# A change to a kernel

A Trainium2 kernel in Tile. Each change is traced through the code before it is run; then its result is given, and at the end why.

## The inputs

From the reference program:

~~~python
D_MODEL = 1024
BATCH = 1
SEQ = 256
DEPTH = 2
D_MIX = D_MODEL
S5_WIDTH = D_MIX // 4
S5_GROUP = 16
S5_NGROUPS = S5_WIDTH // S5_GROUP
S5_STATE = 64
SSD_WIDTH = (3 * D_MIX) // 8
SSD_HEADDIM = 64
SSD_HEADS = SSD_WIDTH // SSD_HEADDIM
SSD_NGROUPS = 2
SSD_STATE = 128
SSD_CHUNK = 128
GDN_WIDTH = D_MIX - S5_WIDTH - SSD_WIDTH
GDN_HEADDIM = 64
GDN_HEADS = GDN_WIDTH // GDN_HEADDIM
GDN_CHUNK = 64
CONV_K = 4
D_FF = 3584
N_EXPERTS = 8
TOP_K = 2
N_DENSE = (DEPTH + 1) // 2
N_MOE = DEPTH // 2
EPS = 1e-6
SSD_CONV_DIM = SSD_WIDTH + 2 * SSD_NGROUPS * SSD_STATE
GDN_CONV_DIM = 3 * GDN_WIDTH
IN_SIZES = (S5_WIDTH, SSD_WIDTH, SSD_CONV_DIM, SSD_HEADS, GDN_CONV_DIM, GDN_WIDTH, GDN_HEADS, GDN_HEADS)
D_IN_PROJ = sum(IN_SIZES)
IN_SPLITS = tuple(sum(IN_SIZES[:i + 1]) for i in range(len(IN_SIZES) - 1))
kernel_name = "hymba_s5_ssd_gdn_moe_trunk"
_first_inputs = setup_inputs
_narrow_inputs = setup_inputs
~~~

The reference program's inputs, by name, type and shape:

~~~text
x: float32 [1, 256, 1024]
norm_mix: float32 [2, 1024]
w_in: float32 [2, 1024, 3090]
w_out: float32 [2, 1024, 1024]
s5_a_re: float32 [2, 16, 64]
s5_a_im: float32 [2, 16, 64]
s5_b_re: float32 [2, 16, 64, 16]
s5_b_im: float32 [2, 16, 64, 16]
s5_c_re: float32 [2, 16, 16, 64]
s5_c_im: float32 [2, 16, 16, 64]
s5_d: float32 [2, 16, 16]
s5_log_step: float32 [2, 16]
s5_w_glu: float32 [2, 256, 256]
s5_norm: float32 [2, 256]
ssd_conv_w: float32 [2, 4, 896]
ssd_conv_b: float32 [2, 896]
ssd_dt_bias: float32 [2, 6]
ssd_a_log: float32 [2, 6]
ssd_d: float32 [2, 6]
ssd_norm: float32 [2, 384]
gdn_conv_w: float32 [2, 4, 1152]
gdn_a_log: float32 [2, 6]
gdn_dt_bias: float32 [2, 6]
gdn_norm: float32 [2, 64]
norm_ffn: float32 [2, 1024]
ff_w_gate: float32 [1, 1024, 3584]
ff_w_up: float32 [1, 1024, 3584]
ff_w_down: float32 [1, 3584, 1024]
moe_router: float32 [1, 1024, 8]
moe_w_gate: float32 [1, 8, 1024, 3584]
moe_w_up: float32 [1, 8, 1024, 3584]
moe_w_down: float32 [1, 8, 3584, 1024]
norm_final: float32 [1024]
~~~

## The kernel

This version passes the check below. Parts that the changes do not touch are left out, as marked.

~~~python
import math
from contextlib import ExitStack, contextmanager
import concourse.bass as bass
import concourse.tile as tile
from concourse import mybir
from concourse._compat import with_exitstack
F32 = mybir.dt.float32
F32R = mybir.dt.float32r
BF = mybir.dt.bfloat16
I32 = mybir.dt.int32
U8 = mybir.dt.uint8
AF = mybir.ActivationFunctionType
OP = mybir.AluOpType
AX = mybir.AxisListType
EPS = 1e-6
D = 1024
S = 256
# ... lines 18 to 35 left out
def tile_hymba_trunk(ctx: ExitStack, tc: tile.TileContext, p: dict, out: bass.AP):
    nc = tc.nc
    const = ctx.enter_context(tc.tile_pool(name="const", bufs=1))
# ... lines 39 to 41 left out
    cur = {}
    class act:
        @staticmethod
        def tile(shape, dt, **kw):
            return cur['p'].tile(shape, dt, **kw)
# ... lines 47 to 54 left out
    def using(pool):
        old = cur['p']
        cur['p'] = pool
        yield
        cur['p'] = old
    @contextmanager
    def stage_pool(name, words, bufs, side="left"):
# ... lines 62 to 68 left out
    V, A, G, T = nc.vector, nc.scalar, nc.gpsimd, nc.tensor
    def ps(tag, name, shape=(128, 512), dt=F32):
        return psum.tile(list(shape), dt, tag=tag, name=name, bufs={"P": 2, "S": 2, "G": 4}[tag])
    col_i = act.tile([128, 128], I32, name="col_i")
    G.iota(col_i, pattern=[[1, 128]], base=0, channel_multiplier=0)
    row_i = act.tile([128, 128], I32, name="row_i")
    G.iota(row_i, pattern=[[0, 128]], base=0, channel_multiplier=1)
    ident = const.tile([128, 128], F32, name="ident")
    V.tensor_tensor(out=ident, in0=col_i, in1=row_i, op=OP.is_equal)
# ... lines 78 to 81 left out
    V.tensor_tensor(out=up_inc, in0=col_i, in1=row_i, op=OP.is_ge)
    lo_str = const.tile([128, 128], F32, name="lo_str")
    V.tensor_tensor(out=lo_str, in0=col_i, in1=row_i, op=OP.is_lt)
    neg_bf = const.tile([128, 128], BF, name="neg_bf")
    V.tensor_scalar(out=neg_bf, in0=lo_str, scalar1=-1e30, scalar2=None, op0=OP.mult)
    iota_f = const.tile([128, 128], F32, name="iota_f")
    V.tensor_scalar(out=iota_f, in0=col_i, scalar1=1, scalar2=None, op0=OP.add)
# ... lines 89 to 95 left out
    V.tensor_tensor(out=xr_i, in0=col_i, in1=row_i, op=OP.bitwise_xor)
    up_str = act.tile([128, 128], I32, name="up_str")
    V.tensor_tensor(out=up_str, in0=col_i, in1=row_i, op=OP.is_gt)
# ... lines 99 to 103 left out
        V.tensor_scalar(out=t_i, in0=xr_i, scalar1=lv, scalar2=None, op0=OP.logical_shift_right)
        V.tensor_scalar(out=t_i, in0=t_i, scalar1=1, scalar2=None, op0=OP.is_equal)
        V.tensor_tensor(out=m, in0=t_i, in1=up_str, op=OP.mult)
        lmask[b] = m
    X = const.tile([128, 2, D], F32, name="X")
# ... lines 109 to 146 left out
        V.tensor_scalar(out=half2, in0=par2[:, :72], scalar1=0.5, scalar2=None, op0=OP.mult)
        columns(rows1, par1[:, 32:114], 82)
        V.tensor_scalar(out=half1[:, 32:112], in0=par1[:, 32:112], scalar1=0.5, scalar2=None, op0=OP.mult)
        V.tensor_scalar(out=half1[:, 112:114], in0=par1[:, 112:114], scalar1=4.0, scalar2=None, op0=OP.mult)
        V.tensor_tensor(out=wr, in0=wr, in1=bc(par1[:, 24:32], NE), op=OP.mult)
# ... lines 152 to 158 left out
    def load(src, k, n, more=None, parts=1):
        slot = cur['ring'][cur['pos'] % len(cur['ring'])]
# ... lines 161 to 172 left out
    def stage(src, on=V):
# ... lines 174 to 182 left out
        A.activation(out=h, in_=src, func=AF.Copy)
        on.tensor_tensor(out=l, in0=src, in1=h.bitcast(F32), op=OP.subtract)
# ... lines 185 to 187 left out
        T.matmul(o, lhsT=lh, rhs=rh, start=start, stop=False)
        T.matmul(o, lhsT=lh, rhs=rl, start=False, stop=False)
        T.matmul(o, lhsT=ll, rhs=rh, start=False, stop=stop)
# ... lines 191 to 193 left out
        V.tensor_scalar(out=y.bitcast(I32), in0=a.bitcast(I32), scalar1=-0.5, scalar2=float(0x5f3759df),
                        op0=OP.mult, op1=OP.add)
        for _ in range(3):
# ... lines 197 to 200 left out
    def exact_exp(o, x, t, q):
        MG = 12582912.0
        V.tensor_scalar(out=t, in0=x, scalar1=1.0 / math.log(2.0), scalar2=MG, op0=OP.mult, op1=OP.add)
        V.tensor_scalar(out=t, in0=t, scalar1=-MG, scalar2=-126.0, op0=OP.add, op1=OP.max)
        V.tensor_scalar(out=t, in0=t, scalar1=127.0, scalar2=None, op0=OP.min)
        c1 = 0.693359375
        V.scalar_tensor_tensor(out=q, in0=t, scalar=-c1, in1=x, op0=OP.mult, op1=OP.add)
        V.scalar_tensor_tensor(out=q, in0=t, scalar=c1 - math.log(2.0), in1=q, op0=OP.mult, op1=OP.add)
        V.tensor_scalar(out=q, in0=q, scalar1=-0.36, scalar2=0.36, op0=OP.max, op1=OP.min)
        V.tensor_scalar(out=o, in0=q, scalar1=1.0 / 40320, scalar2=None, op0=OP.mult)
        for c in (5040, 720, 120, 24, 6, 2, 1):
            V.scalar_tensor_tensor(out=o, in0=o, scalar=1.0 / c, in1=q, op0=OP.add, op1=OP.mult)
        V.tensor_scalar(out=t.bitcast(I32), in0=t, scalar1=127.0, scalar2=2.0 ** 23, op0=OP.add, op1=OP.mult)
        V.scalar_tensor_tensor(out=o, in0=o, scalar=1.0, in1=t, op0=OP.add, op1=OP.mult)
# ... lines 215 to 217 left out
            j = act.tile([128, 512], F32, name="sqj", bufs=1)
            A.activation(out=j, in_=X[:, n, f * 512:f * 512 + 512], func=AF.Square, accum_out=ss[:, f:f + 1])
        a = act.tile([128, 1], F32, name=f"ms{n}")
        V.tensor_tensor(out=a, in0=ss[:, 0:1], in1=ss[:, 1:2], op=OP.add)
        V.tensor_scalar(out=a, in0=a, scalar1=1.0 / D, scalar2=EPS, op0=OP.mult, op1=OP.add)
# ... lines 223 to 227 left out
                j = act.tile([128, 512], F32, name="sqj", bufs=1)
                A.activation(out=j, in_=X[:, n, f * 512:f * 512 + 512], func=AF.Square, accum_out=ss[:, n, f:f + 1])
        a = (pool or act).tile([128, 2], F32, name="msr")
        V.tensor_tensor(out=a, in0=ss[:, :, 0], in1=ss[:, :, 1], op=OP.add)
        V.tensor_scalar(out=a, in0=a, scalar1=1.0 / D, scalar2=EPS, op0=OP.mult, op1=OP.add)
        return a, rsqrt(a, [128, 2], "xr", pool)
    def along(r, pool):
        pb = ps("G", "prb")
# ... lines 236 to 238 left out
        A.activation(out=rB, in_=pb[:, 0:S], func=AF.Copy)
# ... lines 240 to 251 left out
                pt = ps("G", "pthT")
# ... lines 253 to 276 left out
    def s5_small():
# ... lines 278 to 281 left out
        are, aim = par3[:, 0:16], par3[:, 16:32]
# ... lines 283 to 288 left out
        V.tensor_tensor(out=ang, in0=aim, in1=stp, op=OP.mult)
        MG = 12582912.0
        V.tensor_scalar(out=tmp, in0=ang, scalar1=1.0 / (2 * math.pi), scalar2=MG, op0=OP.mult, op1=OP.add)
        V.tensor_scalar(out=tmp, in0=tmp, scalar1=-MG, scalar2=None, op0=OP.add)
        c1 = 6.28125
        c2 = 0.0019350051879882812
# ... lines 295 to 298 left out
        V.tensor_scalar(out=ang, in0=ang, scalar1=PI_, scalar2=-PI_, op0=OP.min, op1=OP.max)
        V.scalar_tensor_tensor(out=tmp2, in0=ang, scalar=-1.0, in1=ang, op0=OP.mult, op1=OP.max)
        V.tensor_scalar(out=tmp2, in0=tmp2, scalar1=-1.0, scalar2=math.pi / 2, op0=OP.mult, op1=OP.add)
        A.activation(out=sn, in_=ang, func=AF.Sin)
        A.activation(out=cs, in_=tmp2, func=AF.Sin)
        ex = t16("ex")
        V.tensor_tensor(out=ex, in0=are, in1=stp, op=OP.mult)
        exact_exp(mag, ex, t16("ext"), t16("exq"))
        V.tensor_tensor(out=s5m4, in0=mag, in1=mag, op=OP.mult)
        V.tensor_tensor(out=s5m4, in0=s5m4, in1=s5m4, op=OP.mult)
        V.memset(s5pre[:, 0, :], 1.0)
        V.memset(s5pim[:, 0, :], 0.0)
        V.tensor_tensor(out=s5pre[:, 1, :], in0=mag, in1=cs, op=OP.mult)
        V.tensor_tensor(out=s5pim[:, 1, :], in0=mag, in1=sn, op=OP.mult)
        V.tensor_tensor(out=den, in0=are, in1=are, op=OP.mult)
        V.tensor_tensor(out=tmp, in0=aim, in1=aim, op=OP.mult)
        V.tensor_tensor(out=den, in0=den, in1=tmp, op=OP.add)
        V.reciprocal(out=den, in_=den)
        fre, fim = s5f[:, 0, :], s5f[:, 1, :]
        V.scalar_tensor_tensor(out=fre, in0=s5pre[:, 1, :], scalar=-1.0, in1=are, op0=OP.add, op1=OP.mult)
        V.tensor_tensor(out=tmp, in0=s5pim[:, 1, :], in1=aim, op=OP.mult)
        V.tensor_tensor(out=fre, in0=fre, in1=tmp, op=OP.add)
        V.tensor_tensor(out=fre, in0=fre, in1=den, op=OP.mult)
# ... lines 322 to 340 left out
        prev = (cs, sn)
        for k in range(1, 8):
# ... lines 343 to 350 left out
            prev = (c, s)
    def s5_prep(l, keep, ET, EB, EC, tag="S"):
# ... lines 353 to 364 left out
        rs = keep.tile([128, 8, 64], F32, name="rs")
# ... lines 366 to 419 left out
        for q in range(2):
            for g in range(2):
                r_ = slice(64 * g, 64 * g + 64)
                A.activation(out=cm[r_, q, :, 1:5, 16 * g:16 * g + 16], in_=cd[r_, q], func=AF.Copy)
                A.activation(out=cm[r_, q, :, 0, 16 * g:16 * g + 16], in_=cT[r_, q], func=AF.Copy,
                             scale=1.0 if q == 0 else -1.0)
# ... lines 426 to 445 left out
    def conv(src, rB, wcols, bias, dst, half=True):
# ... lines 447 to 449 left out
        acc = act.tile([128, S], F32, name="cacc", tag="cacc", bufs=2)
# ... lines 451 to 474 left out
    def proj_tok(src, hT, n_cols, tag, more=None):
        pts = [ps(tag, f"ptok{n}") for n in range(2)]
        for k4 in range(2):
            raw = load(src[512 * k4:512 * k4 + 512, :], 4, n_cols,
                       None if more is None else more[512 * k4:512 * k4 + 512, :])
            for k2 in range(2):
                w3 = stage(raw[:, 2 * k2:2 * k2 + 2, :])
                for n in range(2):
                    for kk in range(2):
                        k = 4 * k4 + 2 * k2 + kk
                        mm3(pts[n][:, :n_cols], tuple(h[:, k, n * 128:n * 128 + 128] for h in hT),
                            tuple(w[:, kk, :] for w in w3), k == 0, k == 7)
        return pts
    @contextmanager
    def s5scope(l):
# ... lines 490 to 492 left out
        with scope(f"s5w{l}", "right") as keep:
            with scope("s5p", "right"):
                *_, w = s5_prep(l, keep, *[{'G': G, 'V': V}[x] for x in S5E])
# ... lines 496 to 503 left out
    def layer_mix(l, pm):
# ... lines 505 to 538 left out
        mark('gate', l)
# ... lines 540 to 542 left out
        for n in range(2):
# ... lines 544 to 546 left out
            A.activation(out=beta[:, n, :], in_=ptz[n][:, 384:390], func=AF.Tanh, scale=rhal[n])
            thz = act.tile([128, 384], F32, name="thz", tag="tz", bufs=1)
            A.activation(out=thz, in_=ptz[n][:, 0:384], func=AF.Tanh, scale=rhal[n])
# ... lines 550 to 554 left out
        for q in range(5):
            wdth = 256 if q < 4 else 128
            raw = load(win[:, C_QKV + 256 * q:C_QKV + 256 * q + wdth], 8, wdth)
            pp = ps("G", "pqkv")
            proj_ch(raw, hT, pp)
            for c in range(wdth // 128):
                ch = 2 * q + c
                conv(pp[:, c * 256:c * 256 + 256], rB, gcols(ch), None, qkv_dst[ch], not SIL[l])
# ... lines 563 to 569 left out
        A.activation(out=e_, in_=e_, func=AF.Exp, scale=-1.0)
# ... lines 571 to 623 left out
        with scope("late", "right"):
# ... lines 625 to 744 left out
            def gdn_out(n):
# ... lines 746 to 751 left out
                V.tensor_reduce(out=mo, in_=tq, axis=AX.X, op=OP.add)
# ... lines 753 to 763 left out
                A.activation(out=mh, in_=v3, func=AF.Identity, scale=half1[:, 112 + l:113 + l])
# ... lines 765 to 810 left out
            with using(pm):
# ... lines 812 to 819 left out
                for c0, wdth, ch0 in ((C_B, 256, 3), (C_C, 256, 5), (C_XS, 256, 0), (C_XS + 256, 128, 2)):
                    raw = load(win[:, c0:c0 + wdth], 8, wdth)
                    pp = ps("P", "pxbc")
                    proj_ch(raw, hT, pp)
                    for c in range(wdth // 128):
                        ch = ch0 + c
                        conv(pp[:, c * 256:c * 256 + 256], rB, scols(ch), half1[:, 88 + l * 7 + ch:89 + l * 7 + ch], dst[ch])
# ... lines 827 to 829 left out
                for n in range(2):
                    tz = act.tile([128, 384], F32, name="tz", tag="tz", bufs=1)
                    A.activation(out=tz, in_=ptz[n][:, 0:384], func=AF.Tanh, scale=rhal[n])
                    V.scalar_tensor_tensor(out=zs_[:, n, :], in0=tz, scalar=1.0, in1=ptz[n][:, 0:384], op0=OP.add, op1=OP.mult)
            with using(pm):
                hscope.__exit__(None, None, None)
            mark('s5p', l)
            with s5scope(l) as s5w:
                mark('s5c', l)
                with scope("s5x", "right") if l == 0 else using(x5):
                    UV = act.tile([128, 8, 64], F32, name="UV", tag="UV")
                    puv = ps("S", "puv")
                    for b in range(4):
                        for i in range(4):
                            T.matmul(puv.rearrange("p (c i j) -> p c i j", c=2, i=4)[32 * b:32 * b + 32, :, i, :],
                                     lhsT=ident[:, 32 * i:32 * i + 32], rhs=UC[:, :, b, :], start=True, stop=True,
                                     tile_position=(0, 32 * b))
# ... lines 847 to 851 left out
                    rc, rs_ = (s5w[x].rearrange("p t j -> p (t j)") for x in ('rc', 'rs'))
# ... lines 853 to 889 left out
                    A.activation(out=y2, in_=y2, func=AF.Tanh, scale=math.sqrt(2.0 / math.pi))
# ... lines 891 to 894 left out
                    for i in range(4):
                        for b in range(4):
                            T.matmul(pyc.rearrange("p (c b j) -> p c b j", c=2, b=4)[32 * i:32 * i + 32, :, b, :],
                                     lhsT=ident[:, 32 * b:32 * b + 32], rhs=g2[:, i::4, :], start=True, stop=True,
                                     tile_position=(0, 32 * i))
# ... lines 900 to 907 left out
                    A.activation(out=tg, in_=pgl, func=AF.Tanh, scale=0.25)
# ... lines 909 to 940 left out
            with scope("ssd"):
                xdt = [act.tile([128, 6, 64], F32, name=f"xdt{n}") for n in range(2)]
                xD = [act.tile([128, 6, 64], F32, name=f"xD{n}") for n in range(2)]
                for n in range(2):
                    px = ps("P", "px")
                    for j in range(3):
                        T.transpose(px[:, j * 128:j * 128 + 128], xT[:, j, n * 128:n * 128 + 128], ident)
                    px3 = px[:, 0:384].rearrange("p (h d) -> p h d", h=6)
# ... lines 949 to 986 left out
                ms = act.tile([128, 4], F32, name="ms")
                for n in range(2):
# ... lines 989 to 1002 left out
                    V.tensor_reduce(out=ms[:, 2 * n:2 * n + 2], in_=tq.rearrange("p (g h) d -> p g (h d)", g=2), axis=AX.X, op=OP.add)
                if raw_x:
                    ge = act.tile([128, 2], F32, name="ge")
                    V.tensor_scalar(out=ge, in0=xa, scalar1=4 * EPS, scalar2=None, op0=OP.mult)
                    V.scalar_tensor_tensor(out=ms.rearrange("p (n g) -> p n g", n=2), in0=ms.rearrange("p (n g) -> p n g", n=2),
                                           scalar=1.0 / 192, in1=bc(ge, 2), op0=OP.mult, op1=OP.add)
                else:
                    V.tensor_scalar(out=ms, in0=ms, scalar1=1.0 / 192, scalar2=4 * EPS, op0=OP.mult, op1=OP.add)
                fs = rsqrt(ms, [128, 4], "fs")
                for n in range(2):
# ... lines 1013 to 1017 left out
                    for j in range(3):
# ... lines 1019 to 1021 left out
                        A.activation(out=mh, in_=src, func=AF.Identity, scale=wc)
# ... lines 1023 to 1029 left out
        accs = [[ps("SP"[n], f"acc{n}{f}") for f in range(2)] for n in range(2)]
        staged = {}
        seq = tuple(range(8))
        raw = {}
        for i, k in enumerate(seq):
            if k not in raw:
                two = k + 1 < 8 and i + 1 < 8 and seq[i + 1] == k + 1
                r = load(wo[128 * k:128 * k + (256 if two else 128), :], 2 if two else 1, 1024)
                for j in range(1 + two):
                    raw[k + j] = r[:, j:j + 1, :]
            staged[k] = stage(raw[k])
            if i < 5:
                order = [(k, n, f) for n in range(2) for f in range(2)]
            elif i == 7:
                order = [(kk, n, f) for n in range(2) for f in range(2) for kk in seq[5:]] if FF[0] else \
                    [(kk, n, f) for n in range(2) for kk in seq[5:] for f in range(2)]
            else:
                continue
            for kk, n, f in order:
                mx = (m5h[:, kk], m5l[:, kk]) if kk < 2 else [(mixs if kk < 5 else mixg)[:, q, (kk - 2) % 3] for q in range(2)]
                mm3(accs[n][f], tuple(m[:, n * 128:n * 128 + 128] for m in mx),
                    tuple(w[:, 0, f * 512:f * 512 + 512] for w in staged[kk]), kk == seq[0], kk == seq[7])
        mark('xadd', l)
        for n in range(2):
            for f in range(2):
                xs = X[:, n, f * 512:f * 512 + 512]
                V.tensor_tensor(out=xs, in0=xs, in1=accs[n][f], op=OP.add)
        mark(None, l)
    def ffn_dense(hT, pt, beside):
        wg, wu, wd = p['ff_w_gate'][0], p['ff_w_up'][0], p['ff_w_down'][0]
        accs = [[ps("PS"[n], f"acc{n}{f}") for f in range(2)] for n in range(2)]
        for m in range(7):
            gh = act.tile([128, 4, S], F32R, name="gh", bufs=2)
            glo = act.tile([128, 4, S], F32R, name="glo", bufs=2)
            for hf in range(2):
                pg, pu = ps("G", "pfg"), ps("G", "pfu")
                pgu = [(pp, load(w[:, m * 512 + hf * 256:m * 512 + hf * 256 + 256], 8, 256)) for pp, w in ((pg, wg), (pu, wu))]
                if FF[2] and m + hf == 0:
                    w3s = [stage(w, on=on) for (_, w), on in zip(pgu, ({0: (V, V), 1: (V, G), 2: (G, G), 3: (G, V)}[FF[3]]))]
                    for q, c, kh in ((0, 0, 0), (1, 0, 0), (0, 0, 1), (0, 1, 0), (0, 1, 1), (1, 0, 1), (1, 1, 0), (1, 1, 1)):
                        for k in range(4 * kh, 4 * kh + 4):
                            mm3(pgu[q][0][:, 256 * c:256 * c + 256], tuple(w[:, k, c * 128:c * 128 + 128] for w in w3s[q]),
                                tuple(h[:, k, :] for h in hT), k == 0, k == 7)
                else:
                    for pp, w in pgu:
                        proj_ch(w, hT, pp)
                if m + hf == 0:
                    with tc.high_priority(offset=FF[5]):
                        with using(pt):
                            _, r = rows_rstd()
# ... lines 1080 to 1085 left out
                hh = gh[:, hf * 2:hf * 2 + 2, :].rearrange("p c s -> p (c s)")
                hl = glo[:, hf * 2:hf * 2 + 2, :].rearrange("p c s -> p (c s)")
# ... lines 1088 to 1092 left out
            for c2 in range(2):
                w3.append(stage(load(wd[m * 512 + c2 * 256:m * 512 + c2 * 256 + 256, :], 2, 1024)))
                if m < 6:
                    order = [(c2 * 2 + cc, n, f) for cc in range(2) for n in range(2) for f in range(2)]
                elif FF[1]:
                    order = [(c, n, f) for n in range(2) for f in range(2) for c in range(4)] if c2 else ()
                else:
                    order = [(c, n, f) for n in range(2) for c in range(4) for f in range(2)] if c2 else ()
# ... lines 1101 to 1104 left out
        for n in range(2):
            for f in range(2):
                xs = X[:, n, f * 512:f * 512 + 512]
                V.scalar_tensor_tensor(out=xs, in0=accs[n][f], scalar=r[:, n:n + 1], in1=xs, op0=OP.mult, op1=OP.add)
    def route(cw, rk, cnt, r):
        caps = act.tile([1, 8], F32, name="caps")
        G.memset(caps, 16.0)
        for e in range(NE):
            if len(GROUPS[e]) > 1:
                G.memset(caps[:, e:e + 1], float(sum(n for _, n in GROUPS[e])))
# ... lines 1115 to 1117 left out
        for n in range(2):
            xT = act.tile([128, 2, 4, 128], F32, name="xT", bufs=2)
            for k4 in range(2):
                pt = ps("G", "ptxT")
                for kk in range(4):
                    k = k4 * 4 + kk
                    T.transpose(pt[:, kk * 128:kk * 128 + 128], X[:, n, k * 128:k * 128 + 128], ident)
                o = xT[:, k4].rearrange("p k s -> p (k s)")
                if k4:
# ... lines 1127 to 1131 left out
        with ExitStack() as st:
            if MO:
                st.enter_context(tc.issue_after(la.ins)), st.enter_context(tc.issue_after(lv.ins))
            _, rr = rows_rstd()
# ... lines 1136 to 1148 left out
        V.tensor_reduce(out=ng, in_=gt, axis=AX.X, op=OP.add)
# ... lines 1150 to 1160 left out
        def rest():
# ... lines 1162 to 1167 left out
            V.tensor_reduce(out=cnt[:, 8:9], in_=over, axis=AX.X, op=OP.max)
# ... lines 1169 to 1175 left out
            V.tensor_reduce(out=den, in_=cw, axis=AX.X, op=OP.add)
            V.reciprocal(out=den, in_=den)
            V.tensor_tensor(out=den, in0=den, in1=r, op=OP.mult)
            V.tensor_tensor(out=cw, in0=cw, in1=bc(den, 8), op=OP.mult)
        return rest
    FEW = 32
# ... lines 1182 to 1191 stand in the diff
        c_ = sum(PLACE[k_][1] for k_ in PLACE)
        for e_, f_ in batch_:
            PLACE[e_, f_] = (sum(v_[1] for v_ in PLACE.values()), dict(GROUPS[e_])[f_])
        BOUNDS.append((c_, sum(v_[1] for v_ in PLACE.values())))
    NCOL = BOUNDS[-1][1]
# ... lines 1197 to 1208 stand in the diff
            slot = cur['ring'][cur['pos'] % len(cur['ring'])]
            cur['pos'] += 1
            v = slot[:, :2048].rearrange("p (k n) -> p k n", k=2)
            src = wd[e][256 * i:256 * i + 256, :].rearrange("(p k) n -> p k n", k=2)
            if e == STEPS[-1][0] and i > 11:
                for k in range(2):
                    nc.sync.dma_start(v[:, k], src[:, k])
# ... lines 1216 to 1231 stand in the diff
        cw = act.tile([128, 2, 8], F32, name="cw")
        rk = act.tile([128, 2, 8], F32, name="rkk")
        cnt = act.tile([1, 10], I32, name="cnt")
        r = act.tile([128, 2], F32, name="r")
        RS = {k: i for i, k in enumerate(PLACE)}
        rsl = act.tile([128, len(RS) + 1], F32, name="rsl")
        G.memset(rsl, 1.0)
        cws = rsl[:, len(RS):]
        xs = act.tile([128, 8, NCOL - 128], F32, name="xs")
        xw = act.tile([128, 8, 256], F32R, name="xw")
        def one_hot(dst, n, e, first, on=G):
            io = iota_f[:, :n].unsqueeze(1).to_broadcast([128, dst.shape[2] // n, n])
            for i in range(2):
# ... lines 1245 to 1252 stand in the diff
            for n in range(2):
                T.transpose(pt[:, n * 128:n * 128 + 128], oh[:, n, :], ident)
            A.activation(out=ot.rearrange("p n s -> p (n s)"), in_=pt, func=AF.Copy)
            return ot
        def rows(e, first=0):
            o, n = PLACE[e, first]
            if n == 128:
# ... lines 1260 to 1268 stand in the diff
            def step(k):
# ... lines 1270 to 1278 stand in the diff
                    A.activation(out=hi, in_=px[:, :128], func=AF.Identity, scale=w)
                    V.scalar_tensor_tensor(out=lo, in0=px[:, :128], scalar=w, in1=hi.bitcast(F32), op0=OP.mult, op1=OP.subtract)
                    c += 128
                o = c - 128 * (c > PLACE[7, 0][0])
                A.activation(out=xs[:, k, o:o + c1 - c], in_=px[:, c - c0:], func=AF.Identity, scale=w)
            return [lambda k=k: step(k) for k in range(8)]
        def slot_scale(o, oh, r=r.unsqueeze(2)):
            m, k = o.shape[0], oh.shape[2]
            pr = ps("G", "prs", (128, 1))[:m]
            for i in range(0, m, k):
                for n in range(2):
# ... lines 1290 to 1302 stand in the diff
                one_hot(od, PLACE[e, first][1], e, first)
# ... lines 1304 to 1335 stand in the diff
                            T.matmul(pgu[q], lhsT=xw[:, k, xo:xo + 128], rhs=part[:, kk],
                                     start=k == 0 and xo == 0 and part is h, stop=k == 7 and part is l)
            def split_down(acc, h2, w, c2, m):
                for cc in range(2):
                    c = c2 * 2 + cc
                    h, l = (x[:, 0] for x in staged(w[:, cc:cc + 1]))
                    for part, q in ((h, 0), (h, 1), (l, 0)):
                        for f in range(2):
                            T.matmul(acc[f], lhsT=h2[:, q, c * 128:c * 128 + 128], rhs=part[:, f * 512:f * 512 + 512],
                                     start=m + c + q == 0 and part is h, stop=m == 6 and c == 3 and part is l)
            def turn_split(sg):
                pt = ps("G", "pmt")
                for c in range(4):
                    T.transpose(pt[:, c * 128:c * 128 + 128], of_block(sg, c), ident)
                h = act.tile([128, 2, 512], F32R, name="ht", tag="y", bufs=3)
# ... lines 1351 to 1365 stand in the diff
                A.activation(out=sg, in_=pgu[0], func=AF.Silu, scale=rs)
                V.tensor_tensor(out=sg, in0=sg, in1=pgu[1], op=OP.mult)
                return sg
# ... lines 1369 to 1375 left out
            def gated(pt, n, tag):
                v = pt[:, 0:8 * n].rearrange("p (c q s) -> p c q s", c=4, q=2)
                h = act.tile([128, 4, n], F32, name="hs", tag=tag)
                A.activation(out=h, in_=v[:, :, 0], func=AF.Silu)
                V.tensor_tensor(out=h, in0=h, in1=v[:, :, 1], op=OP.mult)
                return h
            def turn_half(g, tag):
                pt = ps("G", "pmts")
# ... lines 1384 to 1399 stand in the diff
                    for f in range(2):
                        T.matmul(acc[f], lhsT=h[:, c], rhs=w[:, cc, f * 512:f * 512 + 512], start=m == 0 and c == 0, stop=m == 6 and c == 3)
            def half_down(acc, h, w, c2, m):
                for cc in range(2):
                    c = c2 * 2 + cc
                    for f in range(2):
                        T.matmul(acc[64 * f:64 * f + 64], lhsT=h[:, c, :], rhs=w[:, cc, f * 512:f * 512 + 512],
                                 start=m == 0 and c == 0, stop=m == 6 and c == 3, tile_position=(0, 64 * f), skip_group_check=True)
            def few_down(acc, h, w, c2, m):
                for j in range(4):
                    f, cc = j // 2, j % 2
                    T.matmul(acc[32 * j:32 * j + 32], lhsT=h[:, c2 * 2 + cc, :], rhs=w[:, cc, f * 512:f * 512 + 512],
                             start=m + c2 == 0, stop=m == 6 and c2 == 1, tile_position=(0, 32 * j), skip_group_check=True)
            def put(e, pz, n, f):
                xs = X[:, n, f * 512:f * 512 + 512]
                V.scalar_tensor_tensor(out=xs, in0=pz, scalar=cw[:, n, e:e + 1], in1=xs, op0=OP.mult, op1=OP.add)
            def split(acc, by=None):
                y = act.tile([128, 2, 512], F32R, name="y", tag="y", bufs=3)
                if by is None:
                    A.activation(out=y[:, 0], in_=acc, func=AF.Copy)
                    V.tensor_tensor(out=y[:, 1], in0=acc, in1=y[:, 0].bitcast(F32), op=OP.subtract)
                else:
                    A.activation(out=y[:, 0], in_=acc, func=AF.Identity, scale=by)
                    V.scalar_tensor_tensor(out=y[:, 1], in0=acc, scalar=by, in1=y[:, 0].bitcast(F32), op0=OP.mult, op1=OP.subtract)
                return y
            def final(src, wF):
# ... lines 1426 to 1432 stand in the diff
                V.tensor_scalar(out=a, in0=a, scalar1=1.0 / D, scalar2=EPS, op0=OP.mult, op1=OP.add)
                q = rsqrt(a, [128, 2], "xr")
                for n in range(2):
                    o = act.tile([128, D], F32, name="of", tag="y", bufs=3)
# ... lines 1437 to 1440 left out
            pzs, ots = {}, {}
# ... lines 1442 to 1449 left out
            def put_back(e, wide, halves):
                hy = [(split(a), ot) for a, ot in halves]
                def half(f, yw):
                    for n in range(2):
                        pz = ps("G", "psc")
                        of = [(wide[1][:, n, :], yw[:, q]) for q in range(2)] if wide else []
                        of += [x for y, ot in hy for x in parts_of(y, ot, n, f)]
                        for j, (o, y) in enumerate(of):
                            T.matmul(pz, lhsT=o, rhs=y, start=j == 0, stop=j == len(of) - 1)
# ... lines 1459 to 1463 left out
            def put_wide(e, acc, ot):
                for f in range(2):
                    y = split(acc[f])
                    for n in range(2):
                        pz = ps("G", "psc")
                        for q in range(2):
                            T.matmul(pz, lhsT=ot[:, n, :], rhs=y[:, q], start=q == 0, stop=q == 1)
# ... lines 1471 to 1500 stand in the diff
                                for f in range(2):
# ... lines 1502 to 1545 stand in the diff
                        pzs[n, f] = ps("G", "psc")
                        T.matmul(pzs[n, f], lhsT=ident, rhs=X[:, n, f * 512:f * 512 + 512], start=True, stop=False)
                down(*prev)
# ... lines 1549 to 1555 stand in the diff
                    if m < 7:
                        pp = [[ps("G", "pmg") for q in range(2)] for t in range(nt)]
                        for k2 in range(4):
                            w = take()
                            for t in range(nt):
                                wide_up(pp[t], tiles[t][0], w, k2)
                        sgs = [gate(pp[t], tiles[t][2], f'gs{t}') for t in range(nt)]
                    if m > 0:
                        for c2 in range(2):
                            w = take()
                            for t in range(nt):
                                wide_down(acc[t], hts[t], w, c2, m - 1)
                    if m < 7:
                        hts = [turn(sg) for sg in sgs]
                for t in range(nt):
                    put_wide(e, acc[t], tiles[t][1])
            def general(x0, xt):
                V.tensor_copy(x0, X)
                for e in range(NE):
                    first = more(e, 128, xt[0], x0, 0)
                    n_tok = nc.values_load(cnt[0:1, e:e + 1], min_val=0, max_val=S)
                    with tc.If(n_tok > 128) as c:
                        expert(e, [first, more(e, 128, xt[1], x0)])
                    with c.Else():
                        expert(e, [first])
                final(lambda n, f: X[:, n, f * 512:f * 512 + 512], norm_weight())
            over = nc.values_load(cnt[0:1, 8:9], min_val=0, max_val=S)
            at = cur['pos']
# ... lines 1584 to 1587 left out
            with c.Else():
                cur['ring'], cur['pos'] = ring, at
# ... lines 1590 to 1593 left out
    for l in range(2):
        with scope(f"mix{l}") as pm:
            layer_mix(l, pm)
        if l == 0:
# ... lines 1598 to 1600 left out
            with stage_pool("stgf", 2048, 2, "right"), scope("ffn") as pm, scope("ffnT", "right") as pt:
# ... lines 1602 to 1604 left out
                with scope("s5p", "right") as p5:
                    cur['p'] = pm
                    prep = s5_prep(1, kp, G, G, G, "G")
                    def step():
                        with using(p5):
# ... lines 1610 to 1643 left out
~~~

## The check

Each version is built for the chip and then run in the instruction-level simulator with its race detector on. The run must end, and the outputs must be finite and agree with the reference within bounds. A version can fail by a data race, a semaphore race, a deadlock, NaN or inf, wrong values, a read of memory that it has not written, or a refusal by the build. The simulator fills memory that was never written with NaN and refuses most reads of bytes that still belong to an earlier tile. Tile gives a tile its slot at its first write; tiles of one tag take their slots in the order in which the code first writes them, while other ready work may be reordered; a deadlock over slots is found when the kernel is built.

## Change 1, to the kernel above

~~~diff
--- before.py
+++ after.py
@@ -1182,10 +1182,12 @@
     GROUPS = {e: [(0, 64)] for e in (2, 3, 4, 5, 6)}
     GROUPS.update({e: [(0, 64), (64, FEW)] for e in (0, 1)})
     GROUPS[7] = [(0, 128), (128, FEW)]
-    BESIDE = [(e, m) for e in (3, 4, 5) for m in range(7)]
-    STEPS = [(2, 0), (2, 1), (2, 2), (0, 0), (0, 1), (2, 3), (0, 2), (0, 3), (2, 4), (0, 4), (2, 5), (0, 5), (2, 6), (0, 6)]
-    STEPS += [x for m in range(7) for x in BESIDE[3 * m:3 * m + 1] + [(7, m)] + BESIDE[3 * m + 1:3 * m + 3]]
-    STEPS += [(1, 0), (6, 0), (1, 1), (6, 1), (1, 2), (1, 3), (6, 2), (1, 4), (6, 3), (1, 5), (6, 4), (1, 6), (6, 5), (6, 6)]
+    TWO = [(0, 1), (2, 3), (4, 5), (6,)]
+    BESIDE = [(e, ms) for e in (3, 4, 5) for ms in TWO]
+    STEPS = [(e, ms) for ms in TWO for e in (2, 0)]
+    for i_, x_ in enumerate(BESIDE):
+        STEPS += [x_] + [(7, (m_,)) for m_, at_ in enumerate((0, 1, 2, 4, 5, 6, 8)) if at_ == i_]
+    STEPS += [(e, ms) for ms in TWO for e in (1, 6)]
     BATCHES = [[(2, 0)], [(7, 0), (7, 128), (0, 0), (0, 64)], [(3, 0), (4, 0), (5, 0), (6, 0), (1, 0), (1, 64)]]
     PLACE, BOUNDS = {}, []
     for batch_ in BATCHES:
@@ -1197,12 +1199,13 @@
     def moe(ring):
         wg, wu, wd = p['moe_w_gate'][0], p['moe_w_up'][0], p['moe_w_down'][0]
         cur['ring'], cur['pos'] = ring, 0
-        def load_up(e, m, k2):
+        def load_up(e, ms, j):
             slot = cur['ring'][cur['pos'] % len(cur['ring'])]
             cur['pos'] += 1
-            v = slot[:, :2048].rearrange("p (k n) -> p k n", k=4)
+            two = len(ms)
+            v = slot[:, :2048].rearrange("p (q k n) -> p q k n", q=2, n=512 * two)
             for q, w in enumerate((wg, wu)):
-                nc.sync.dma_start(v[:, 2 * q:2 * q + 2], w[e][256 * k2:256 * k2 + 256, m * 512:m * 512 + 512]
+                nc.sync.dma_start(v[:, q], w[e][256 // two * j:256 // two * (j + 1), ms[0] * 512:ms[0] * 512 + 512 * two]
                                   .rearrange("(k p) n -> p k n", p=128))
             return v
         def load_down(e, i):
@@ -1216,16 +1219,13 @@
             else:
                 nc.sync.dma_start(v, src)
             return v
-        def ups(e, m):
-            return [lambda k2=k2: load_up(e, m, k2) for k2 in range(4)]
-        def downs(e, m):
-            return [lambda i=i: load_down(e, i) for i in (2 * m, 2 * m + 1)]
         def w_loads(steps):
-            out, prev = [], None
-            for x in steps:
-                out += ups(*x) + (downs(*prev) if prev else [])
-                prev = x
-            return out + downs(*prev)
+            out, prev = [], []
+            for e, ms in list(steps) + [(0, ())]:
+                out += [lambda e=e, ms=ms, j=j: load_up(e, ms, j) for j in range(4 * len(ms))]
+                out += prev
+                prev = [lambda e=e, i=i: load_down(e, i) for m in ms for i in (2 * m, 2 * m + 1)]
+            return out
         def of_block(g, c):
             return g[:, 256 * (c // 2) + c % 2:256 * (c // 2) + 256:2]
         wcol = par1[:, 24:32]
@@ -1245,8 +1245,9 @@
                 on.tensor_scalar(out=dst[:, i].rearrange("p (r n) -> p r n", n=n), in0=io, scalar1=rk[:, i, e:e + 1],
                                 scalar2=-float(first), op0=OP.subtract, op1=OP.is_equal)
         def gather(px, k, oh, src):
-            for n in range(2):
-                T.matmul(px, lhsT=src[:, n, k * 128:k * 128 + 128], rhs=oh[:, n, :], start=n == 0, stop=n == 1)
+            for i, x in enumerate(src):
+                for n in range(2):
+                    T.matmul(px, lhsT=x[:, n, k * 128:k * 128 + 128], rhs=oh[:, n, :], start=i + n == 0, stop=i + n == len(src))
         def turned(oh, **kw):
             ot = act.tile([128, 2, 128], F32R, name="ohT", **kw)
             pt = ps("G", "ptoh", (128, 256))
@@ -1260,9 +1261,11 @@
                 return xw
             o -= 128 * (o > PLACE[7, 0][0])
             return xs[:, :, o:o + n]
-        def take_in(b, on=G, **kw):
+        def take_in(b, on=G, parts=None, **kw):
             c0, c1 = BOUNDS[b]
-            oh = act.tile([128, 2, c1 - c0], F32, name="oh", **kw)
+            oh = act.tile([128, 2, c1 - c0], F32R if parts else F32, name="oh", **kw)
+            src = [X]
+            oh32 = oh.bitcast(F32) if parts else oh
             for e, first in BATCHES[b]:
                 o, n = PLACE[e, first]
                 one_hot(oh[:, :, o - c0:o - c0 + n], n, e, first, on)
@@ -1270,9 +1273,11 @@
                 if k == 7:
                     for e, first in BATCHES[b]:
                         o, n = PLACE[e, first]
-                        slot_scale(rsl[:max(64, n), RS[e, first]:RS[e, first] + 1], oh[:, :, o - c0:o - c0 + n])
+                        slot_scale(rsl[:max(64, n), RS[e, first]:RS[e, first] + 1], oh32[:, :, o - c0:o - c0 + n])
                 px = ps("G", "pxe")[:, :c1 - c0]
-                gather(px, k, oh, X)
+                if parts and k % 4 == 0:
+                    src[:] = parts(k)
+                gather(px, k % 4 if parts else k, oh, src)
                 c, w = c0, wcol[:, k:k + 1]
                 if BATCHES[b][0] == (7, 0):
                     hi, lo = xw[:, k, :128], xw[:, k, 128:]
@@ -1290,13 +1295,15 @@
                     T.matmul(pr[i:i + k], lhsT=oh[:, n], rhs=r[:, n], start=n == 0, stop=n == 1,
                              **(dict(tile_position=(0, i), skip_group_check=True) if k < m else {}))
             A.activation(out=o, in_=pr, func=AF.Copy)
+        pmoe = cur['p']
+        def with_moe(f):
+            with using(pmoe):
+                return f()
         with scope("nrm"):
             ready = [f() for f in w_loads(STEPS)[:len(ring)]]
             rest = route(cw, rk, cnt, r)
-            todo = take_in(0, V)
+            first = with_moe(lambda: take_in(0, V))
             rest()
-            for f in todo:
-                f()
         with scope("experts"):
             def back(e, first=0):
                 od = act.tile([128, 2, 128], F32, name="od", tag="t2_c", bufs=2)
@@ -1304,32 +1311,35 @@
                 def rest():
                     if e == STEPS[-1][0]:
                         slot_scale(cws, od, cw[:, :, e:e + 1])
-                    ots[e, first] = turned(od, tag="ohT", bufs=5)
+                    ots[e, first] = turned(od, tag="ohT", bufs=4)
                 return rest
             def more(e, n, x, x0, first=128):
                 oh = act.tile([128, 2, 128], F32, name="ohm", tag="t2_c", bufs=2)
                 one_hot(oh, n, e, first)
                 for k in range(8):
                     px = ps("G", "pxm", (128, n))
-                    gather(px, k, oh[:, :, :n], x0)
+                    gather(px, k, oh[:, :, :n], [x0])
                     A.activation(out=x[:, k], in_=px, func=AF.Identity, scale=wcol[:, k:k + 1])
                 rs = act.tile([128, 1], F32, name="rs", tag="rs", bufs=2)
                 slot_scale(rs, oh)
-                return x, turned(oh, tag="ohT", bufs=5), rs
+                return x, turned(oh, tag="ohT", bufs=4), rs
             def wide_up(pgu, x, w, k2):
                 for q in range(2):
                     for kk in range(2):
                         k = 2 * k2 + kk
-                        T.matmul(pgu[q], lhsT=x[:, k], rhs=w[:, 2 * q + kk, :], start=k == 0, stop=k == 7)
+                        T.matmul(pgu[q], lhsT=x[:, k], rhs=w[:, q, kk], start=k == 0, stop=k == 7)
             def staged(src):
                 h, l = (act.tile([128, 1024], F32R, name=t, tag=t, bufs=3).rearrange("p (k n) -> p k n", k=src.shape[1])
                         for t in ("his", "los"))
                 A.activation(out=h, in_=src, func=AF.Copy)
                 V.tensor_tensor(out=l, in0=src, in1=h.bitcast(F32), op=OP.subtract)
                 return h, l
+            def split_x(k):
+                h, l = staged(X[:, :, 128 * k:128 * k + 512])
+                return [h, l]
             def split_up(pgu, w, k2):
                 for q in range(2):
-                    h, l = staged(w[:, 2 * q:2 * q + 2])
+                    h, l = staged(w[:, q])
                     for part, xo in ((h, 0), (h, 128), (l, 0)):
                         for kk in range(2):
                             k = 2 * k2 + kk
@@ -1351,15 +1361,13 @@
                 A.activation(out=h[:, 0], in_=pt, func=AF.Copy)
                 V.tensor_tensor(out=h[:, 1], in0=pt, in1=h[:, 0].bitcast(F32), op=OP.subtract)
                 return h
-            def half_up(pp, x, w, k2):
-                for kk in range(2):
-                    k = 2 * k2 + kk
-                    for q in range(2):
-                        T.matmul(pp[64 * q:64 * q + 64], lhsT=x[:, k, :], rhs=w[:, 2 * q + kk, :], start=k == 0, stop=k == 7,
-                                 tile_position=(0, 64 * q), skip_group_check=True)
+            def half_up(pp, x, w, k):
+                for q in range(2):
+                    T.matmul(pp[64 * q:64 * q + 64], lhsT=x[:, k, :], rhs=w[q], start=k == 0, stop=k == 7,
+                             tile_position=(0, 64 * q), skip_group_check=True)
             def few_up(pp, x, w, k2):
                 for j in range(4):
-                    T.matmul(pp[32 * j:32 * j + 32], lhsT=x[:, 2 * k2 + j % 2, :], rhs=w[:, j, :], start=k2 == 0, stop=k2 == 3,
+                    T.matmul(pp[32 * j:32 * j + 32], lhsT=x[:, 2 * k2 + j % 2, :], rhs=w[j % 2][j // 2], start=k2 == 0, stop=k2 == 3,
                              tile_position=(0, 32 * j), skip_group_check=True)
             def gate(pgu, rs, tag):
                 sg = act.tile([128, 512], F32, name="sg", tag=tag)
@@ -1384,16 +1392,16 @@
                 for c in range(4):
                     T.transpose(pt[:, c * 128:c * 128 + 128], of_block(g, c), ident)
                 return gated(pt, 64, tag)
-            def turn_few(g):
+            def turn_few(g, tag):
                 pt = ps("G", "pmtf")
                 for c in range(4):
                     T.transpose(pt[:, c * 128:c * 128 + 128], of_block(g, c), ident)
                 v = pt.rearrange("p (c q j s) -> p (c q) j s", c=4, q=2, j=2)
-                t = act.tile([128, 8 * FEW], F32, name="tf", tag="tf")
+                t = act.tile([128, 8 * FEW], F32, name="tf", tag="t2_c", bufs=2)
                 V.tensor_copy(t.rearrange("p (c s) -> p c s", s=FEW), v[:, :, 0])
                 V.tensor_tensor(out=t.rearrange("p (c s) -> p c s", s=FEW), in0=t.rearrange("p (c s) -> p c s", s=FEW),
                                 in1=v[:, :, 1], op=OP.add)
-                return gated(t, FEW, "hf")
+                return gated(t, FEW, tag)
             def wide_down(acc, h, w, c2, m):
                 for cc in range(2):
                     c = c2 * 2 + cc
@@ -1426,7 +1434,7 @@
                 ss = act.tile([128, 2, 2], F32, name="ssf")
                 for n in range(2):
                     for f in range(2):
-                        j = act.tile([128, 512], F32, name="sqj", tag="gsf")
+                        j = act.tile([128, 512], F32, name="sqj", tag="gf0")
                         A.activation(out=j, in_=src(n, f), func=AF.Square, accum_out=ss[:, n, f:f + 1])
                 a = ss[:, :, 0]
                 V.tensor_tensor(out=a, in0=a, in1=ss[:, :, 1], op=OP.add)
@@ -1471,30 +1479,30 @@
                         put(e, pz, n, f)
             def stream(ready):
                 acc, prev, late, turns = {}, None, [], {}
-                two, one = (take_in(b, tag="y", bufs=3) for b in (1, 2))
-                todo = [lambda i=i: [f() for f in two[i:i + 2]] for i in range(0, 8, 2)] + one
+                for f in first:
+                    f()
+                todo = [take_in(b, parts=split_x, tag="y", bufs=3) for b in (1, 2)]
+                todo = [todo[0]] + [todo[1][i:i + 3] for i in (0, 3, 6)]
                 loads = w_loads(STEPS)[len(ready):]
                 ready = list(ready)
                 def take():
                     return ready.pop(0) if ready else loads.pop(0)()
-                def gap():
-                    if todo:
-                        todo.pop(0)()
-                def down(e, m, hs):
+                def down(e, ms, hs):
                     split_ = GROUPS[e][0][1] == 128
-                    if m == 0:
+                    if ms[0] == 0:
                         acc[e] = [ps("P", "macc")] if len(GROUPS[e]) > 1 else [ps("S", "macc")]
                         if split_:
                             acc[e] = [acc[e] + [ps("P", "macc")]]
                         if len(GROUPS[e]) > 1:
                             acc[e].append(ps("PS"[split_], "maccf"))
-                    w = [take(), take()]
-                    for c2 in range(2):
-                        (split_down if split_ else half_down)(acc[e][0], hs[0], w[c2], c2, m)
-                    if len(hs) > 1:
+                    for m, h in zip(ms, hs):
+                        w = [take(), take()]
                         for c2 in range(2):
-                            few_down(acc[e][1], hs[1], w[c2], c2, m)
-                    if (e, m) == STEPS[-1]:
+                            (split_down if split_ else half_down)(acc[e][0], h[0], w[c2], c2, m)
+                        if len(h) > 1:
+                            for c2 in range(2):
+                                few_down(acc[e][1], h[1], w[c2], c2, m)
+                    if (e, ms) == STEPS[-1]:
                         y = split(acc[e][0], cws)
                         for n in range(2):
                             for q in range(2):
@@ -1502,44 +1510,71 @@
                                     o, v = parts_of(y, ots[e, 0], n, f)[q]
                                     T.matmul(pzs[n, f], lhsT=o, rhs=v, start=False, stop=q == 1)
                         final(lambda n, f: pzs[n, f], cur['wF'])
-                    elif m == 6:
+                    elif ms[-1] == 6:
                         assert not todo
-                        of = [(a, ots[e, first]) for a, (first, _) in zip(acc[e], GROUPS[e])]
+                        of = [(a, ots[e, f]) for a, (f, _) in zip(acc[e], GROUPS[e])]
                         late.extend(put_back(e, of[0], of[1:]) if split_ else put_back(e, None, of))
-                for e, m in STEPS:
+                def up(e, ms):
                     split_, few = GROUPS[e][0][1] == 128, len(GROUPS[e]) > 1
-                    rs = [rsl[:, RS[e, first]:RS[e, first] + 1] for first, _ in GROUPS[e]]
-                    pgu = [ps("G", "pmg") for _ in range(1 + split_)]
-                    pgf = ps("G", "pmf") if few else None
+                    rs = [rsl[:, RS[e, f]:RS[e, f] + 1] for f, _ in GROUPS[e]]
+                    pgu = [ps("G", "pmg") for _ in range(1 + split_) for _ in ms]
+                    pgf = [ps("G", "pmf") for _ in ms] if few else None
                     for k4 in range(2):
-                        w = [take(), take()]
-                        for k2 in range(2):
+                        for k2 in (2 * k4, 2 * k4 + 1):
+                            if len(ms) == 2:
+                                w2 = [take(), take()]
+                                w = [[[v[:, q, 0, 512 * i:512 * i + 512] for q in range(2)] for v in w2] for i in range(2)]
+                            else:
+                                v = take()
+                                w = [[[v[:, q, kk] for q in range(2)] for kk in range(2)]]
+                            wf = w if len(ms) == 2 else wf + w if k2 % 2 else w
                             if split_:
-                                split_up(pgu, w[k2], 2 * k4 + k2)
+                                split_up(pgu, v, k2)
                             else:
-                                half_up(pgu[0], rows(e, 0), w[k2], 2 * k4 + k2)
+                                for kk in range(2):
+                                    for i in range(len(ms)):
+                                        half_up(pgu[i], rows(e, 0), w[i][kk], 2 * k2 + kk)
+                            if few and (len(ms) == 2 or k2 % 2):
+                                for i, x in enumerate(wf):
+                                    if len(ms) == 2:
+                                        few_up(pgf[i], rows(e, GROUPS[e][1][0]), x, k2)
+                                    else:
+                                        few_up(pgf[0], rows(e, GROUPS[e][1][0]), x, k2 - 1 + i)
+                    out = []
+                    for i in range(len(ms)):
+                        if split_:
+                            g = gate(pgu, rs[0], "gs0")
+                        else:
+                            g = act.tile([128, 512], F32, name="gs", tag=f"gs{i}")
+                            A.activation(out=g, in_=pgu[i], func=AF.Identity, scale=rs[0])
+                        gf = None
                         if few:
-                            for k2 in range(2):
-                                few_up(pgf, rows(e, GROUPS[e][1][0]), w[k2], 2 * k4 + k2)
-                        if late:
-                            late.pop(0)()
-                    if split_:
-                        g = gate(pgu, rs[0], "gs0")
-                    else:
-                        g = act.tile([128, 512], F32, name="gs", tag="gs0")
-                        A.activation(out=g, in_=pgu[0], func=AF.Identity, scale=rs[0])
-                    if few:
-                        gf = act.tile([128, 512], F32, name="gs", tag="gsf")
-                        V.tensor_scalar(out=gf, in0=pgf, scalar1=rs[1], scalar2=None, op0=OP.mult)
-                    gap()
+                            gf = act.tile([128, 512], F32, name="gs", tag=f"gf{i}")
+                            V.tensor_scalar(out=gf, in0=pgf[i], scalar1=rs[1], scalar2=None, op0=OP.mult)
+                        out.append((g, gf))
+                    return out
+                for e, ms in STEPS:
+                    gs = up(e, ms)
                     if prev:
+                        n_late = len(late)
                         down(*prev)
-                    gap()
+                        for f in late[:n_late]:
+                            f()
+                        del late[:n_late]
+                    if todo:
+                        for f in todo.pop(0):
+                            f()
                     if e in turns:
                         turns.pop(e)()
-                    if 2 <= m < 2 + len(GROUPS[e]):
-                        turns[e] = back(e, GROUPS[e][m - 2][0])
-                    prev = (e, m, [turn_split(g) if split_ else turn_half(g, "hs0")] + ([turn_few(gf)] if few else []))
+                    at = ms[0] // (1 if e == 7 else 2) - 1
+                    if 0 <= at < len(GROUPS[e]):
+                        turns[e] = back(e, GROUPS[e][at][0])
+                    hs = []
+                    for i, (g, gf) in enumerate(gs):
+                        hs.append([turn_split(g) if GROUPS[e][0][1] == 128 else turn_half(g, f"hs{i}")])
+                        if gf is not None:
+                            hs[-1].append(turn_few(gf, f"hf{i}"))
+                    prev = (e, ms, hs)
                 cur['wF'] = norm_weight()
                 for n in range(2):
                     for f in range(2):
@@ -1549,7 +1584,7 @@
             def expert(e, tiles):
                 nt = len(tiles)
                 acc = [[ps("PS"[t], f"macc{t}{f}") for f in range(2)] for t in range(nt)]
-                rest = w_loads([(e, m) for m in range(7)])
+                rest = w_loads([(e, (m,)) for m in range(7)])
                 def take():
                     return rest.pop(0)()
                 for m in range(8):
~~~

### Trace

**Step 1. Hunks in order.**
- `STEPS` entries become `(e, ms)` with `ms` a tuple of one or two blocks; the order changes.
- `load_up` views a ring slot as `p (q k n)`; `w_loads` is rewritten.
- `gather` takes a list of sources; `take_in` gains `parts`, an F32R `oh` and `oh32`.
- Batch 0's `oh` moves to pool `pmoe`, and its thunks move into `stream`.
- `ohT` goes from 5 to 4 buffers. `wide_up`, `split_up`, `half_up` and `few_up` re-index `w`; `split_x` is new.
- `turn_few` moves `t` to tag `t2_c`; tags `gs1`, `gf0`, `gf1`, `hs1`, `hf0`, `hf1` appear; `sqj` uses `gf0`.
- `stream` is rewritten: `up`, `down`, `late` and `todo` all change. `expert` passes `(m,)`.

**Step 2. Loads against takes.** A pair gives n=1024 and k=1, so 2·1·1024 = 2048 words; a single gives 2·2·512 = 2048. With `two`=2 the row slice is `128*j` to `128*(j+1)`, j=0..7. `up` takes two slots for each of four `k2`, so eight. A single takes four loads of 256 rows. `w_loads` emits a step's ups, then the previous step's downs; `stream` calls `up(e, ms)` and then `down(*prev)`. The trailing `(0, ())` emits only the last downs. `expert` takes 4 ups and then 2 downs per m, in agreement.

**Step 3. Weight indices.** Old `w[:, j, :]` meant q=j//2, kk=j%2; new `w[j % 2][j // 2]` selects the same under `w[i][kk][q]`. In a single step `wf` holds `k2-1` and `k2`, consumed with index `k2 - 1 + i`. First trip k2=0: `wf = w`; k2=1: two entries, indices 0 and 1; k2=3: indices 2 and 3. For few pairs, start falls at k2=0 and stop at 3. These agree.

**Step 4. Gather.** Does `stop=i + n == len(src)` fire once? One source: only (0,1). Two: only (1,1). `split_x(0)` covers columns 0–511 and `split_x(4)` covers 512–1023, shape [128,2,512], filling the 1024-word `his` and `los`; `k % 4` indexes within. Batch 2 is cut as k=0–2, 3–5, 6–7, and k=3 reuses the k=0 split. Only expert 7 also uses `his`/`los` in `stream`, and it starts at step 9. `oh` widths are 256 and 352, at most 2816 bytes, inside the 4096-byte `y` tile. Both matmul operands are F32R; the one-hot values 0 and 1 are exact.

**Step 5. Are rows ready?** Batch 0 runs before the loop and feeds (2,(0,1)). Batch 1 runs in step 0, before (0,(0,1)). Batch 2 finishes in step 3; expert 3 enters at step 8. Those gathers precede the first residual write into X, because expert 2 ends its downs in step 7. `oh` in `pmoe` outlives `nrm`; `keep.tile` inside `scope("s5p", "right")` is the same kind of nested use.

**Step 6. PSUM.** A pair with few takes two `pgu` and two `pgf`, four G banks; the `g`/`gf` copies free them before any later G tile needs one. S goes in order 2, 3, 7, 4, 5, 6: expert 7's first down comes after expert 2's `split`, and expert 4's after expert 3's. P goes 0, 7, 1, each pair being read before the next starts.

**Step 7. Does `t2_c` with two buffers deadlock?** At (0,(2,3)), `od` of expert 2 and `od` of expert 0 are live, and `turn_few` asks for a third tile. Expert 2's `od` is freed by `turns.pop(e)()` in (2,(4,5)). That transpose needs only `od`, `ident` and a G bank. Two blocked `pmtf` hold two G banks, and the two `pgu` of (2,(4,5)) take the other two and are evacuated into `gs0`/`gs1`, whose former readers have run. `ptoh` then gets a bank, and `od` frees. Only `few_down` waits, and it is not needed by that transpose. Ready work may go ahead, so no cycle shows. (7,(1,)) with expert 3's `od` has the same form.

**Step 8. `y`.** In step 8 expert 2's split still holds one tile and `put_back(0)` takes two: three of three. Expert 2's late thunks then run and free theirs before a `turn_split`. This fits.

**Step 9. Space.** `gs1` already exists through `f'gs{t}'`. `gf1` adds 2048, `hs1` 1024 and `hf1` 512, unless `expert` already has those tags, and the batch 0 `oh` adds 512; `tf` and one `ohT` give back 2048. Growth is about 2 KiB; the total cannot be formed.

**Step 10. Are the late thunks all run?** The lines are:

`n_late = len(late)` / `down(*prev)` / `for f in late[:n_late]:` / `del late[:n_late]`.

Thunks appended by a `down` therefore run only in the following step. First case: `down(2,(6,))` in step 7 appends, and step 8 runs them. Middle case: `down(7,(6,))` runs in (5,(2,3)), and its thunks run in (5,(4,5)).

Last case: `STEPS += [(e, ms) for ms in TWO for e in (1, 6)]` ends with (1,(4,5)), (6,(4,5)), (1,(6,)), (6,(6,)). In the final step `prev` is (1,(6,)). `late` is empty, so `n_late` is 0. `down` reaches `elif ms[-1] == 6:` and extends `late` with expert 1's thunks; the loop runs `late[:0]`, and no step follows.

**Step 11. Does anything after the loop drain them?** What follows is `cur['wF'] = norm_weight()`, the `pzs[n, f]` matmuls from `ident` and X, and `down(*prev)`. That `down` has `(e, ms) == STEPS[-1]`, so it goes through `split(acc[e][0], cws)` to `final` and never touches `late`. `def expert` follows. The old order ended (1,6), (6,5), (6,6), so expert 1's down fell in step (6,5) and the two `late.pop(0)()` of step (6,6) ran its halves.

**Step 12. What is lost?** The tail of `put_back` is left out, but its return was called through `late.pop(0)()`, so it holds callables, and the printed `half(f, yw)` does the scatter into `psc`. Only `split` runs at the call. Expert 1's 64- and 32-slot groups never reach X, and `pzs` is seeded from that X. All bytes read were written, so the result is finite.

**Step 13. Weighing.** The dropped contribution of expert 1 occurs on every schedule whenever tokens are routed to it. The `t2_c` pressure and the small space growth are only possible earlier failures. The forecast is wrong values.

Verdict before the run: it gives wrong values (chance of passing: 7 in 100).

### Result

The version deadlocked.

~~~text
DeadlockException: Deadlock detected!
Tile tf_16489 (needed by I-16490, InstTensorCopy from kernel.py::1401) is waiting for a slot of tag 't2_c' of pool 'experts' (bufs=2); all of that tag's slots are held by od_16304, od_16473.
If the tiles on a line above must be live at the same time, raise bufs= for their tag or give some of them another tag.
  line 1675, in kernel: with _tile.TileContext(nc, schedule_with_timeline_sim=True) as tc:
~~~

## Trying a fix

The message gives both `t2_c` slots to `od_16304` and `od_16473`, while `tf_16489`, first written by I-16490, the `V.tensor_copy` of `turn_few`, waits. Counting creations between them fits expert 2's `od` at (2,(2,3)) and expert 0's at (0,(2,3)). `od_16304` is freed only by `turns.pop(e)()` in (2,(4,5)), which the code writes after this `tf`; the build refutes step 7's claim that the transpose gets ahead. What holds it back is not in the message, likely work queued behind the blocked `few_down`. The line that set it off is `tag="t2_c", bufs=2` in `turn_few`; (7,(1,)) and (1,(4,5)) ask for three tiles likewise. The repair moves `tf` to a tag whose tiles are all freed by earlier code: `his` does that without new space, unlike a separate tag. Steps 10 to 12 name a second slip: expert 1's thunks are never run, so a drain is added.

~~~diff
--- before.py
+++ after.py
@@ -1398,5 +1398,5 @@
                     T.transpose(pt[:, c * 128:c * 128 + 128], of_block(g, c), ident)
                 v = pt.rearrange("p (c q j s) -> p (c q) j s", c=4, q=2, j=2)
-                t = act.tile([128, 8 * FEW], F32, name="tf", tag="t2_c", bufs=2)
+                t = act.tile([128, 8 * FEW], F32, name="tf", tag="his", bufs=3)
                 V.tensor_copy(t.rearrange("p (c s) -> p c s", s=FEW), v[:, :, 0])
                 V.tensor_tensor(out=t.rearrange("p (c s) -> p c s", s=FEW), in0=t.rearrange("p (c s) -> p c s", s=FEW),
@@ -1576,4 +1576,6 @@
                             hs[-1].append(turn_few(gf, f"hf{i}"))
                     prev = (e, ms, hs)
+                for f in late:
+                    f()
                 cur['wF'] = norm_weight()
                 for n in range(2):
~~~

At most two `od` tiles are then live in `t2_c`. A `his` tile is held across steps only by the pending X split, so `tf` finds one of three slots and frees it within `gated`. Its 1024 bytes fit the 4096-byte slot. The drain runs expert 1's scatters before `pzs` takes the four G banks and reads X. Remaining risks are the SBUF total, which cannot be formed from the printed lines, and another slot cycle hidden by this one. Chance of passing: 66 in 100.

The patched version passed the check.

The run confirms that the build gets past the slots and that the results agree; it was not run on a chip. The patch cures the fault; `tf` now shares three slots with `staged`. The drain was not tested alone. "whose tiles are all freed by earlier code" is false: `todo[1][i:i+3]` leaves an X split for later steps, but it holds only one `his` slot. That `few_down` holds work back is a guess.

## Why change 1 failed

The deciding rule is that a tag cannot serve a further tile while all its slots are held and the use that frees one is not scheduled. The message does not print the edge that keeps the releasing transposes from going ahead. Before the change, `tf` had a tag of its own. The second fault's rule: a list of deferred calls must be drained before the code that reads what they write.

On a chip. The build stops while the instructions are being ordered, so no program exists and nothing reaches a chip.

The trace in hindsight. Step 7 found the place, including the three claimants, and closed it wrongly: "Ready work may go ahead, so no cycle shows." It assumed that later-coded transposes would be ordered ahead to free the slot. That reordering is not promised. Step 7 compared the cases only briefly and left out (1,(4,5)), where expert 6's `od` and expert 1's second `od` are both live at `turn_few`.

Step 13 then ranked this as merely "possible" below the lost thunks, although a deadlock at build comes before any values.

Steps 10 to 12 stand by the code, but the wrong values were never run: the first version stopped in the build, and the patched version already drains `late` after the loop, before `pzs` is seeded from X.

To carry over. When a tile moves onto a tag whose tiles stay live across interleaved steps, count the live tiles in code order at each first write; if that tile would exceed `bufs` and the release is coded after the waiting write, do not count on reordering to free a slot.
